# A change to a kernel

A Trainium2 kernel in Tile for eight cores. Each change is traced through the code before it is run; then its result is given, and at the end why.

## The inputs

From the reference program:

~~~python
D_MODEL = 1024
BATCH = 1
SEQ = 1024
DEPTH = 1
PLE_DIM = 256
GDN_HEADS = 4
GDN_HEAD_DIM = 128
GDN_WIDTH = GDN_HEADS * GDN_HEAD_DIM
GDN_CONV = 4
GDN_CHUNK = 64
SB_HEADS = 8
SB_HEAD_DIM = 64
SB_WIDTH = SB_HEADS * SB_HEAD_DIM
SB_BLOCK = 128
D_MIX = GDN_WIDTH + SB_WIDTH
IN_COLS = 4 * GDN_WIDTH + 2 * GDN_HEADS + 3 * SB_WIDTH
N_GROUPS = 8
EXPERTS_PER_GROUP = 8
N_EXPERTS = N_GROUPS * EXPERTS_PER_GROUP
TOP_K = 2
D_EXPERT = D_MODEL // 4
MOE_BLOCK = 128
EPS = 1e-6
kernel_name = 'hybrid_gdn_stickbreak_hmoe_block'
_drawn_inputs = setup_float32
def setup_float32(seed: int = 0) -> dict:
    key = jax.random.key(0)
    ks = jax.random.split(key, 22)
    f32 = jnp.float32
    def normal(k, shape, scale):
        return jax.random.normal(k, shape, f32) * scale
    def gain(k, shape):
        return 1.0 + 0.02 * jax.random.normal(k, shape, f32)
    return {
        'x': normal(ks[0], (BATCH, SEQ, D_MODEL), 1.0),
        'p': normal(ks[1], (DEPTH, BATCH, SEQ, PLE_DIM), 1.0),
        'ln_mix': gain(ks[2], (DEPTH, D_MODEL)),
        'w_in': normal(ks[3], (DEPTH, D_MODEL, IN_COLS), D_MODEL ** -0.5),
        'conv_w': normal(ks[4], (DEPTH, GDN_CONV, 3 * GDN_WIDTH), GDN_CONV ** -0.5),
        'a_log': jnp.log(jax.random.uniform(ks[5], (DEPTH, GDN_HEADS), f32, 1.0, 16.0)),
        'dt_bias': normal(ks[6], (DEPTH, GDN_HEADS), 0.1),
        'gdn_norm_w': gain(ks[7], (DEPTH, GDN_HEAD_DIM)),
        'sb_norm_w': gain(ks[8], (DEPTH, SB_HEAD_DIM)),
        'w_out': normal(ks[9], (DEPTH, D_MIX, D_MODEL), D_MIX ** -0.5),
        'ln_moe': gain(ks[10], (DEPTH, D_MODEL)),
        'w_router_group': normal(ks[11], (DEPTH, D_MODEL, N_GROUPS), D_MODEL ** -0.5),
        'b_router_group': normal(ks[12], (DEPTH, N_GROUPS), 0.01),
        'w_router_expert': normal(ks[13], (DEPTH, D_MODEL, N_EXPERTS), D_MODEL ** -0.5),
        'b_router_expert': normal(ks[14], (DEPTH, N_EXPERTS), 0.01),
        'w_expert_gate': normal(ks[15], (DEPTH, N_EXPERTS, D_MODEL, D_EXPERT), D_MODEL ** -0.5),
        'w_expert_up': normal(ks[16], (DEPTH, N_EXPERTS, D_MODEL, D_EXPERT), D_MODEL ** -0.5),
        'w_expert_down': normal(ks[17], (DEPTH, N_EXPERTS, D_EXPERT, D_MODEL), D_EXPERT ** -0.5),
        'ln_ple': gain(ks[18], (DEPTH, D_MODEL)),
        'w_ple_gate': normal(ks[19], (DEPTH, D_MODEL, D_MODEL), D_MODEL ** -0.5),
        'w_ple_proj': normal(ks[20], (DEPTH, PLE_DIM, D_MODEL), PLE_DIM ** -0.5),
        'ln_final': gain(ks[21], (D_MODEL,)),
    }
def setup_float32(seed=0):
    import zlib
    import numpy as np
    out = dict(_drawn_inputs(seed))
    spreads = {}
    factors = {'a_log': 5.089,
     'dt_bias': 8.0,
     'gdn_norm_w': 5.471,
     'sb_norm_w': 3.176,
     'ln_moe': 3.077,
     'b_router_group': 6.598,
     'b_router_expert': 6.183,
     'ln_ple': 8.0,
     'ln_final': 2.748}
    for name, (base, spread) in spreads.items():
        noise = np.random.default_rng([zlib.crc32(name.encode()), seed]).standard_normal(out[name].shape)
        drawn = base * np.exp(spread * noise) if base else spread * noise
        out[name] = jnp.asarray(drawn.astype(out[name].dtype))
    for name, factor in factors.items():
        out[name] = (out[name] * factor).astype(out[name].dtype)
    return out
def setup_inputs():
    return {k: jnp.asarray(v).astype(jnp.bfloat16) for k, v in setup_float32(0).items()}
~~~

## The kernel

This version passes the check below. Parts that the changes do not touch are left out, as marked.

~~~python
import ml_dtypes
import numpy as np
import concourse.bass as bass
from concourse import mybir
from concourse.libnrt import PhysicalAddress, get_dma_mask_from_physical, logical_to_physical_core_id
F32 = mybir.dt.float32
F32R = mybir.dt.float32r
BF = mybir.dt.bfloat16
FP = mybir.dt.float16
I32 = mybir.dt.int32
U32 = mybir.dt.uint32
A = mybir.ActivationFunctionType
OP = mybir.AluOpType
AX = mybir.AxisListType
GROUPS = [list(range(8))]
P = 128
C = 192
# ... lines 18 to 23 left out
POOL = [mybir.EngineType.Pool]
# ... lines 25 to 31 left out
def _route(arm, rank):
    phys = logical_to_physical_core_id(arm.logical - arm.logical % 8 + rank, arm.node_id_4)
    return PhysicalAddress.from_phys(phys, node_id=arm.node_id_4)
def _engines(mask):
    return bin(mask).count("1")
def _send_all(tc, cc, sem, outs, sends):
    for arm in tc.SwitchCoreId(POOL, n=128):
        me = arm.logical % 8
        for rank, dst, src in sends(me):
            to = _route(arm, rank)
            cc.remote_dma(
                dst,
                src,
                remote_sem=sem,
                pid=to.pnc,
                routing_id=to.rid,
                dma_engine_mask=get_dma_mask_from_physical(arm.pa.phys, to.phys),
            )
        total = 0
        for s in range(8):
            n = sum(1 for rank, _, _ in sends(s) if rank == me)
            total += n * _engines(get_dma_mask_from_physical(_route(arm, s).phys, arm.pa.phys))
        if total:
            cc.wait_inc(sem, total, acquire=outs)
def _send_fused(tc, cc, sem, outs, sends):
# ... lines 57 to 61 left out
    for arm in tc.SwitchCoreId(POOL, n=128):
        me = arm.logical % 8
        pieces = {}
        for rank, dst, src in sends(me):
            to = _route(arm, rank)
            pieces.setdefault(masks(arm, me, rank), []).append(([src], [bass.Dst(dst, rid=to.rid, pnc=to.pnc, write_sem=sem.sem)]))
        cc.remote_dma_fused([bass.RemoteDMATransfer(dma_engine_mask=m, pieces=p) for m, p in pieces.items()])
# ... lines 69 to 72 left out
        if total:
            cc.wait_inc(sem, total, acquire=outs)
def _constants():
# ... lines 76 to 103 left out
    pid = np.zeros((8, P, 2), np.float32)
# ... lines 105 to 107 left out
def kernel(tc, ins, outs):
# ... lines 109 to 112 left out
    mm = nc.tensor.matmul
    act = nc.scalar.activation
    tt = nc.vector.tensor_tensor
    stt = nc.vector.scalar_tensor_tensor
    ts = nc.vector.tensor_scalar
# ... lines 118 to 121 left out
    pid = nc.sync.partition_id()
# ... lines 123 to 128 left out
    def after(later, earlier):
        tc.add_manual_dep(
# ... lines 131 to 133 left out
            reason="table order",
# ... lines 135 to 137 left out
        r.append(act(o, o, A.Exp, scale=-0.5))
# ... lines 139 to 149 left out
    with es:
        cp = es.enter_context(tc.tile_pool(name="consts", bufs=1))
        carry = es.enter_context(tc.tile_pool(name="carry", bufs=1))
        pa = ExitStack()
        early = ExitStack()
        sm = pa.enter_context(tc.tile_pool(name="sm", bufs=1))
        ring = pa.enter_context(tc.tile_pool(name="ring", bufs=2))
        b3 = pa.enter_context(tc.tile_pool(name="b3", bufs=3))
# ... lines 158 to 168 left out
        def one(nm, dt=F32, w=512):
# ... lines 170 to 197 left out
        nc.sync.dma_start(out=cwb[0:64, 0, :], in_=conv[:, bass.ds(pid * 64, 64)].rearrange("t c -> c t"))
        nc.sync.dma_start(out=cwb[64:128, 0, :], in_=conv[:, bass.ds(pid * 64 + 512, 64)].rearrange("t c -> c t"))
        nc.sync.dma_start(out=cwb[0:64, 1, :], in_=conv[:, bass.ds(pid * 64 + 1024, 64)].rearrange("t c -> c t"))
        pidt = carry.tile([P, 2], F32, name="pidt")
        nc.sync.dma_start(out=pidt[:], in_=pidc[bass.ds(pid, 1), :, :].rearrange("o p c -> (o p) c"))
        hv = sm.tile([P, 2], BF, name="hv")
        nc.sync.dma_start(out=hv[:, 0:1], in_=ins["a_log"][0, bass.ds(h, 1)].partition_broadcast(P))
        nc.sync.dma_start(out=hv[:, 1:2], in_=ins["dt_bias"][0, bass.ds(h, 1)].partition_broadcast(P))
# ... lines 206 to 210 left out
        wload(nc.sync, 128, pid * 64 + 1024, 64)
        wload(nc.sync, 192, pid * 64 + 3080, 64)
        wload(nc.sync, 256, pid * 64 + 2056, 64)
        wload(nc.sync, 320, pid * 64 + 2568, 64)
# ... lines 215 to 217 left out
        nc.sync.dma_start(out=nw[:, 0:128], in_=ins["gdn_norm_w"][0, :].partition_broadcast(P))
        nc.sync.dma_start(out=nw[:, 128:192], in_=ins["sb_norm_w"][0, :].partition_broadcast(P))
        xo = carry.tile([P, 1024], BF, name="xo", tag="xo")
        nc.sync.dma_start(out=xo[:], in_=x[bass.ds(pid * 128, P), :])
        cb2 = cp.tile([P, C + 9 * P + 32], BF, name="cb2")
        nc.sync.dma_start(out=cb2[:], in_=bfc[:, 4 * P :])
        wr = carry.tile([P, 8, 72], BF, name="wr", tag="wr")
        nc.sync.dma_start(out=wr[:, :, 0:8], in_=ins["w_router_group"][0, :, :].rearrange("(k p) n -> p k n", p=P))
        nc.sync.dma_start(out=wr[:, :, 8:72], in_=ins["w_router_expert"][0, :, :].rearrange("(k p) n -> p k n", p=P))
        br = carry.tile([P, 72], BF, name="br")
        nc.sync.dma_start(out=br[:, 0:8], in_=ins["b_router_group"][0, :].partition_broadcast(P))
        nc.sync.dma_start(out=br[:, 8:72], in_=ins["b_router_expert"][0, :].partition_broadcast(P))
        lns = carry.tile([P, 3, 8], BF, name="lns")
        for i, nm in enumerate(("ln_moe", "ln_ple")):
            nc.sync.dma_start(out=lns[:, i, :], in_=ins[nm][0, :].rearrange("(k p) -> p k", p=P))
        nc.sync.dma_start(out=lns[:, 2, :], in_=ins["ln_final"][:].rearrange("(k p) -> p k", p=P))
# ... lines 234 to 237 left out
        iotaC = cb2[:, 0:C]
        sel = [cb2[0:16, C + e * P : C + (e + 1) * P] for e in range(9)]
        iota8 = cb2[:, C + 9 * P + 24 : C + 9 * P + 32]
        wgu = [None] * 8
        wdn = [None] * 8
        def load_expert(pool, e):
            if pool is None:
                wf = wo[:].rearrange("p a b -> p (a b)")
# ... lines 246 to 250 left out
            nc.sync.dma_start(out=g[:, :, 0:256], in_=ins["w_expert_gate"][0, e, :, :].rearrange("(k p) n -> p k n", p=P))
            nc.sync.dma_start(out=g[:, :, 256:512], in_=ins["w_expert_up"][0, e, :, :].rearrange("(k p) n -> p k n", p=P))
            nc.sync.dma_start(out=d[:, :, :], in_=ins["w_expert_down"][0, e, :, :].rearrange("(k p) n -> p k n", p=P))
# ... lines 254 to 258 left out
        def wsplit(eng, a, n, cpy):
            W32 = wa.tile([P, 8, n], F32, name=f"W32_{a}", tag=f"W32{a % 256 // 128}")
            eng.tensor_tensor(out=W32[:], in0=WA[:, :, a : a + n], in1=ln64[:].unsqueeze(2).to_broadcast([P, 8, n]), op=OP.mult)
# ... lines 262 to 265 left out
            eng.tensor_tensor(out=Wl[:, :, a : a + n], in0=W32[:], in1=Wh[:, :, a : a + n], op=OP.subtract)
# ... lines 267 to 279 left out
        def row_scales(half):
# ... lines 281 to 285 left out
            tt(out=rhl[:, 1, s], in0=rs[:, s], in1=rhl[:, 0, s], op=OP.subtract)
            rbp = one(f"rbp{half}")
            for b in range(4):
                for i in range(2):
                    mm(rbp[:, b * P : (b + 1) * P], lhsT=rhl[:, i, 4 * half + b : 4 * half + b + 1].to_broadcast([P, P]), rhs=id16, start=i == 0, stop=i == 1)
# ... lines 291 to 294 left out
        for k in range(8):
            act(Wh[:, k, 0:P], WA[:, k, 0:P], A.Copy, scale=ln64[:, k : k + 1])
            stt(out=Wl[:, k, 0:P], in0=WA[:, k, 0:P], scalar=ln64[:, k : k + 1], in1=Wh[:, k, 0:P], op0=OP.mult, op1=OP.subtract)
# ... lines 298 to 313 left out
        def conv_half(j, n, np_):
# ... lines 315 to 317 left out
            for i in range(1, 4):
                stt(out=y[0:np_, o : o + 512], in0=u[0:np_, o + i : o + i + 512], scalar=cwf[0:np_, j, i : i + 1], in1=y[0:np_, o : o + 512], op0=OP.mult, op1=OP.add)
            silus.append(act(y[0:np_, o : o + 512], y[0:np_, o : o + 512], A.Silu))
# ... lines 321 to 335 left out
        cc = pa.enter_context(
            tc.collective(replica_groups=GROUPS, shared_outs=[Qr[:], Kr[:], Vr[:], Sr[:], recvS[:], recvG[:]], sems=5)
        )
        def half_to_pair(dst, src, a):
            def sends(me):
                o = 64 * (me % 2)
                return [(r, dst[o : o + 64, :], src[a : a + 64, 512 * (r % 2) : 512 * (r % 2) + 512]) for r in (me ^ 1, me)]
            return sends
        sq_, sk_ = half_to_pair(Qr, ys[0], 0), half_to_pair(Kr, ys[0], 64)
        _send_all(tc, cc, cc.sems[0], [Qr[:], Kr[:]], lambda me: sk_(me)[:1] + sq_(me)[:1] + sk_(me)[1:] + sq_(me)[1:])
        rsoh = sm.tile([P, 4], F32, name="rsoh")
        tt(out=rsoh[:], in0=rs[:, 4:8], in1=rs[:, 0:4], op=OP.subtract)
        stt(out=rsoh[:], in0=rsoh[:], scalar=pidt[:, 1:2], in1=rs[:, 0:4], op0=OP.mult, op1=OP.add)
        nc.vector.tensor_scalar_mul(out=rsoh[:], in0=rsoh[:], scalar1=1.0 / 64)
        TM = sm.tile([P, 4, 130], F32, name="TM")
        for b in range(4):
            ps = sml(f"tm{b}", F32, 130)
            for k in range(8):
                for W, hl in ((Wh, 0), (Wl, 1)):
                    mm(ps[:], lhsT=xT[:, k, bass.ds(todd * 512 + b * P, P)], rhs=W[:, k, 384:514], start=(k == 0 and hl == 0), stop=(k == 7 and hl == 1))
# ... lines 356 to 359 left out
        def expo(o, i, f=A.Exp, **kw):
            r = act(o, i, f, **kw)
            after(r, tables)
            exps.append(r)
# ... lines 364 to 372 left out
        ts(out=ta[:], in0=TM[:, :, 129], scalar1=dtb[:], scalar2=None, op0=OP.add)
# ... lines 374 to 378 left out
        stt(out=g[:], in0=ta[:], scalar=0.0, in1=tn[:], op0=OP.max, op1=OP.add)
        ts(out=g[:], in0=g[:], scalar1=ea[:], scalar2=-1.0, op0=OP.mult, op1=OP.mult)
# ... lines 381 to 388 left out
        tt(out=glm[:], in0=gc[:, 4:8], in1=gc[:, 0:4], op=OP.subtract)
        expo(glm[:], glm[:])
        bg = sm.tile([P, 4], F32, name="bg")
        tt(out=bg[:], in0=beta[:], in1=egc[:, 0:4], op=OP.mult)
        def bc4(ap):
            return ap.unsqueeze(1).to_broadcast([P, 4, P])
# ... lines 395 to 399 left out
        for j, src in ((1, Kr), (0, Qr)):
            sq = t2(f"sq{j}", "Bq", F32R)
            act(sq[:], src[:], A.Square)
# ... lines 403 to 408 left out
            stt(out=kn[:], in0=src[:], scalar=128.0**-0.5 if j == 0 else 1.0, in1=rn[:], op0=OP.mult, op1=OP.mult)
            nrm.append(kn)
# ... lines 411 to 414 left out
        for b in range(4):
            mm(gbp[:, b * P : (b + 1) * P], lhsT=g[:, b : b + 1].to_broadcast([P, P]), rhs=Ucum, start=True, stop=True)
        DT = t2("DT", "F")
        for b in range(4):
            ts(out=DT[:, b * P : (b + 1) * P], in0=gbp[:, b * P : (b + 1) * P], scalar1=gc[:, b : b + 1], scalar2=0.0, op0=OP.subtract, op1=OP.min)
# ... lines 420 to 422 left out
        tt(out=v4(DT), in0=v4(DT), in1=bc4(smask), op=OP.mult)
        bhl = sm.tile([P, 2, 4], FP, name="bhl")
        nc.vector.tensor_copy(out=bhl[:, 0, :], in_=beta[:])
        tt(out=bhl[:, 1, :], in0=beta[:], in1=bhl[:, 0, :], op=OP.subtract)
        bbp = sml("bbp")
        for b in range(4):
            for i in range(2):
                mm(bbp[:, b * P : (b + 1) * P], lhsT=bhl[:, i, b : b + 1].to_broadcast([P, P]), rhs=id16, start=i == 0, stop=i == 1)
        Bm = t2("Bm", "A")
        tt(out=Bm[:], in0=bbp[:], in1=DT[:], op=OP.mult)
        DTi = t2("DTi", "G")
        nc.gpsimd.tensor_tensor(out=v4(DTi), in0=v4(DT), in1=bc4(id32), op=OP.add)
# ... lines 435 to 439 left out
        tt(out=LT[:], in0=kkp[:], in1=Bm[:], op=OP.mult)
# ... lines 441 to 443 left out
        for nm, tag, lvs in (("LTa", "kbv", (1, 2, 3, 4)), ("LTc", "Wc", (5, 6))):
            t = sm.tile([P, len(lvs), 512], FP, name=nm, tag=tag)
            for i, lv in enumerate(lvs):
                LTb[lv] = t[:, i, :]
        XT = t1("XT0")
        tt(out=v4(XT), in0=v4(LTh), in1=bc4(MT[0]), op=OP.mult)
        tt(out=v4(XT), in0=bc4(id16), in1=v4(XT), op=OP.subtract)
# ... lines 451 to 458 left out
        for lv in range(1, 7):
# ... lines 460 to 475 left out
            tt(out=Xn[:], in0=zp[:], in1=X[:], op=OP.add)
# ... lines 477 to 480 left out
        tt(out=LTl[:], in0=LT[:], in1=LTh[:], op=OP.subtract)
        ix = t2("ix", "A")
        tt(out=v4(ix), in0=bc4(id16), in1=v4(X), op=OP.subtract)
# ... lines 484 to 489 left out
        tt(out=R1[:], in0=ix[:], in1=rp[:], op=OP.subtract)
# ... lines 491 to 495 left out
        tt(out=TT[:], in0=rt[:], in1=XT[:], op=OP.add)
# ... lines 497 to 505 left out
        silus.append(act(sz[:], TM[:, :, 0:128], A.Silu))
# ... lines 507 to 509 left out
        _send_all(tc, cc, cc.sems[1], [Vr[:]], half_to_pair(Vr, ys[1], 0))
# ... lines 511 to 516 left out
        for b in range(4):
            s = slice(b * P, (b + 1) * P)
            act(kbv[:, b * 256 : b * 256 + 128], ktp[:, s], A.Copy, scale=bg[:, b : b + 1])
            ts(out=kd[:, s], in0=ktp[:, s], scalar1=glm[:, b : b + 1], scalar2=None, op0=OP.mult)
# ... lines 521 to 525 left out
        tt(out=qkd[:], in0=kqp[:], in1=DTi[:], op=OP.mult)
# ... lines 527 to 555 left out
        for b in range(4):
            s = slice(b * P, (b + 1) * P)
            stt(out=AT[:, s], in0=id32, scalar=egc[:, 4 + b : 5 + b], in1=ap_[:, s], op0=OP.mult, op1=OP.subtract)
        def step(nm, b, S):
            ps = sml(f"{nm}p{b}", F32, 128)
            s = slice(b * P, (b + 1) * P)
            mm(ps[:], lhsT=AT[:, s], rhs=S, start=True, stop=True)
            Sn = sm.tile([P, P], F32, name=f"{nm}{b}")
            tt(out=Sn[:], in0=ps[:], in1=Bs[:, s], op=OP.add)
            return Sn
        S = Bs[:, 0:P]
        for b in range(1, 4):
            S4 = step("Sz", b, S)
            S = S4[:]
        _send_all(tc, cc, cc.sems[2], [Sr[:]], lambda me: [(me ^ 1, Sr[:], S4[:])])
# ... lines 571 to 574 left out
        tt(out=GT[:], in0=qg[:], in1=gp_[:], op=OP.subtract)
# ... lines 576 to 580 left out
        ts(out=S0[:], in0=Sr[:], scalar1=pidt[:, 1:2], scalar2=None, op0=OP.mult)
        S = S0[:]
        for b in range(4):
            s = slice(b * P, (b + 1) * P)
            mm(ot[:, s], lhsT=GT[:, s], rhs=S, start=False, stop=True, skip_group_check=True)
            if b < 3:
                Sn = step("S", b, S)
                S = Sn[:]
# ... lines 589 to 593 left out
        tt(out=og[:], in0=ot[:], in1=sz[:].rearrange("p b c -> p (b c)"), op=OP.mult)
# ... lines 595 to 598 left out
        ts(out=nwf[:, 0:128], in0=nw[:, 0:128], scalar1=1.0, scalar2=None, op0=OP.mult)
        ts(out=nwf[:, 128:192], in0=nw[:, 128:192], scalar1=1.0, scalar2=None, op0=OP.mult)
        mg = t2("mg", "Bq")
        for b in range(4):
            s = slice(b * P, (b + 1) * P)
            stt(out=mg[:, s], in0=og[:, s], scalar=ro[:, b : b + 1], in1=nwf[:, 0:128], op0=OP.mult, op1=OP.mult)
# ... lines 605 to 610 left out
        tt(out=sendG[:, :, 128:256], in0=v4(gtp), in1=sendG[:, :, 0:128], op=OP.subtract)
# ... lines 612 to 615 left out
        for n in range(2):
# ... lines 617 to 621 left out
            stt(out=Qs[64:128, s], in0=qk[0:64, :], scalar=0.125, in1=Qs[0:64, s], op0=OP.mult, op1=OP.subtract)
            act(Kh[64:128, s], qk[64:128, :], A.Copy)
            act(Kh[0:64, s], qk[64:128, :], A.Copy)
            tt(out=Kl[64:128, s], in0=qk[64:128, :], in1=Kh[64:128, s], op=OP.subtract)
            nc.gpsimd.tensor_copy(out=Kl[0:64, s], in_=Kl[64:128, s])
        dv = sm.tile([P, 1024], F32, name="dv", tag="u0")
        tt(out=dv[64:128, :], in0=us[1][64:128, 2:1026], in1=us[1][64:128, 3:1027], op=OP.subtract)
# ... lines 629 to 636 left out
        early.close()
        pbs = ExitStack()
        pb = pbs.enter_context(tc.tile_pool(name="pb", bufs=1, side="right", reuse_waits="tile"))
        wo = pb.tile([P, 8, 1024], BF, name="wo")
        nc.sync.dma_start(out=wo[:], in_=ins["w_out"][0, :, :].rearrange("(k p) n -> p k n", p=P))
        pb1 = pbs.enter_context(tc.tile_pool(name="pb1", bufs=1, side="right", reuse_waits="tile"))
        for e in range(NPRE):
            load_expert(pb1, e)
        osb = [sm.tile([P, 4, 64], F32, name=f"osb{i}", tag=t) for i, t in enumerate(("TM", "rbc"))]
        sigs = []
        Rs = {}
        def sticks(b):
            L = P * (b + 1)
# ... lines 650 to 658 left out
            sigs.append(act(sg[:, :L], ps[:, :L], A.Sigmoid, scale=-1.0))
            for e in silus + exps:
                after(sigs[-1], e)
            R = b3.tile([P, 1024], F32, name=f"R{b}", tag="R") if b > 3 else sm.tile([P, L], F32, name=f"R{b}", tag=("onr", "LTl", "u1", "y1")[b])
            nc.vector.tensor_tensor_scan(out=R[:, 0:L][:, ::-1], data0=sg[:, 0:L][:, ::-1], data1=sg[:, 0:L][:, ::-1], initial=1.0, op0=OP.mult, op1=OP.min)
            Rs[b] = R
        def values(b):
            L = P * (b + 1)
            R = Rs[b]
            wtp2 = big(f"wtp{b}")
            for j in range(b + 1):
                nc.tensor.transpose(wtp2[:, j * P : (j + 1) * P], R[:, j * P : (j + 1) * P], id32)
# ... lines 671 to 677 left out
            po = (one if b > 2 else sml)(f"po{b}", F32, 64)
# ... lines 679 to 690 left out
        for i in range(2):
            tt(out=ms[:, 4 * i : 4 * i + 4, :], in0=osb[i][:], in1=ro[:, 4 + 4 * i : 8 + 4 * i].unsqueeze(2).to_broadcast([P, 4, 64]), op=OP.mult)
        stp = one("stp")
# ... lines 694 to 696 left out
        tt(out=sendS[:, :, 128:256], in0=v4(stp), in1=sendS[:, :, 0:128], op=OP.subtract)
        def rot(me):
            return [(me + d) % 8 for d in range(8)]
        _send_all(
            tc,
            cc,
            cc.sems[3],
            [recvG[:]],
            lambda me: [(d, recvG[:, me // 2, :], sendG[:, d % 4, :]) for d in rot(me) if d // 4 == me % 2],
        )
        _send_fused(
            tc,
            cc,
            cc.sems[4],
            [recvS[:]],
            lambda me: [
                (d, recvS[64 * (me % 2) : 64 * (me % 2) + 64, me // 2, :], sendS[64 * (d % 2) : 64 * (d % 2) + 64, d // 2, :])
                for d in rot(me)
# ... lines 715 to 718 left out
        for src, off in ((recvG, 0), (recvS, 4)):
            for _ in range(4 if off else 0):
                mm(wm[:], lhsT=id16, rhs=sendS[:, :, 0:128], start=True, stop=True)
            for n in range(2):
                for r in range(4):
                    for hl in range(2):
                        i = mm(
                            xp1[n][:],
                            lhsT=src[:, r, hl * 128 : hl * 128 + 128],
                            rhs=wo[:, off + r, n * 512 : n * 512 + 512],
# ... lines 729 to 732 left out
        pa.close()
        lnf = carry.tile([P, 3, 8], F32, name="lnf")
        nc.vector.tensor_copy(out=lnf[:], in_=lns[:])
        xap = es.enter_context(tc.tile_pool(name="xap", bufs=1, reuse_waits="tile"))
        pb = pbs.enter_context(tc.tile_pool(name="pb2", bufs=1, side="right", reuse_waits="tile"))
        def gated(gate, dst, src):
            nc.gpsimd.tensor_copy(out=dst[0:1, 0, 0:1], in_=gate)
            nc.sync.dma_start(out=dst, in_=src)
        def late_expert(e, gate, g=None, d=None):
            if g is None:
                g = pb.tile([P, 8, 512], BF, name=f"wgu{e}")[:]
                d = pb.tile([P, 2, 1024], BF, name=f"wdn{e}")[:]
            gated(gate, g[:, :, 0:256], ins["w_expert_gate"][0, e, :, :].rearrange("(k p) n -> p k n", p=P))
            gated(gate, g[:, :, 256:512], ins["w_expert_up"][0, e, :, :].rearrange("(k p) n -> p k n", p=P))
            gated(gate, d, ins["w_expert_down"][0, e, :, :].rearrange("(k p) n -> p k n", p=P))
            wgu[e], wdn[e] = g, d
        late_expert(5, recvS[0:1, 0, 0:1])
        payx = xap.tile([P, 1024], BF, name="payx", tag="payx")
        payc = xap.tile([P, 16], BF, name="payc")
        xall = xap.tile([P, 8, 1024], BF, name="xall")
# ... lines 753 to 759 stand in the diff
            wrh = rt_.tile([P, 8, 144], FP, name="wrh")
            wr32 = rt_.tile([P, 8, 72], F32, name="wr32")
            tt(out=wr32[:], in0=wr[:], in1=lnf[:, 0, :].unsqueeze(2).to_broadcast([P, 8, 72]), op=OP.mult)
            nc.vector.tensor_copy(out=wrh[:, :, 0:72], in_=wr32[:])
            tt(out=wrh[:, :, 72:144], in0=wr32[:], in1=wrh[:, :, 0:72], op=OP.subtract)
            x1 = rt_.tile([P, 1024], F32, name="x1")
            xh = rt_.tile([P, 1024], FP, name="xh")
            xl = rt_.tile([P, 1024], FP, name="xl")
            for n in range(2):
                s = slice(512 * n, 512 * n + 512)
                tt(out=x1[:, s], in0=xp1[n][:], in1=xo[:, s], op=OP.add)
# ... lines 771 to 774 left out
                tt(out=xl[:, s], in0=xtp[:], in1=xh[:, s], op=OP.subtract)
                act(payx[:, s], x1[:, s], A.Copy)
            dbg("x1", x1[:])
            n = ag.remote_dma_broadcast_einops(xall[:], payx[:], remote_sem=ag.sems[0], repeat="R p f -> S p R f")
            ag.wait_inc(ag.sems[0], n, acquire=[xall[:]])
# ... lines 780 to 794 left out
            stt(out=lg[:], in0=lp[:], scalar=r2[:], in1=br[:], op0=OP.mult, op1=OP.add)
            dbg("lg", lg[:])
            gm = rt_.tile([P, 8], F32, name="gm")
            gi = rt_.tile([P, 8], U32, name="gi")
# ... lines 799 to 802 left out
            ts(out=oh[:], in0=iota8, scalar1=gif[:], scalar2=None, op0=OP.is_equal)
            em = rt_.tile([P, 8, 8], F32, name="em")
            tt(out=em[:], in0=lg[:, 8:72].rearrange("p (g e) -> p g e", g=8), in1=oh[:].unsqueeze(2).to_broadcast([P, 8, 8]), op=OP.mult)
            el = rt_.tile([P, 8], F32, name="el")
            nc.vector.tensor_reduce(out=el[:], in_=em[:].rearrange("p g e -> p e g"), axis=AX.X, op=OP.add)
            em8 = rt_.tile([P, 8], F32, name="em8")
            ei8 = rt_.tile([P, 8], U32, name="ei8")
            nc.vector.max_with_indices(em8[:], ei8[:], el[:])
            dl = rt_.tile([P, 1], F32, name="dl")
            tt(out=dl[:], in0=em8[:, 1:2], in1=em8[:, 0:1], op=OP.subtract)
            ngm = rt_.tile([P, 1], F32, name="ngm")
            nc.vector.tensor_scalar_mul(out=ngm[:], in0=gm[:, 0:1], scalar1=-1.0)
            ge = rt_.tile([P, 8], F32, name="ge")
            gs = rt_.tile([P, 1], F32, name="gs")
            act(ge[:], lg[:, 0:8], A.Exp, bias=ngm[:], accum_out=gs[:])
            dle = act(dl[:], dl[:], A.Exp)
            eif = rt_.tile([P, 2], F32, name="eif")
            nc.vector.tensor_copy(out=eif[:], in_=ei8[:, 0:2])
            den = rt_.tile([P, 1], F32, name="den")
            stt(out=den[:], in0=dl[:], scalar=1.0, in1=gs[:], op0=OP.add, op1=OP.mult)
            gw = rt_.tile([P, 2], F32, name="gw")
            nc.vector.reciprocal(out=gw[:, 0:1], in_=den[:])
            tt(out=gw[:, 1:2], in0=gw[:, 0:1], in1=dl[:], op=OP.mult)
            o1 = rt_.tile([P, 8], F32, name="o1")
# ... lines 827 to 833 stand in the diff
        n = ag.remote_dma_broadcast_einops(call[:], payc[:], remote_sem=ag.sems[1], repeat="R p f -> S p R f")
        ag.wait_inc(ag.sems[1], n, acquire=[call[:]])
        ag_.close()
        silu_set = preload("silu_and_others", dle)
        gate = payc[0:1, 0:1]
        pt = pb.tile([P, 8, 256], BF, name="pt")
        gated(gate, pt[:], ins["p"][0, 0, :, :].rearrange("(b p) n -> p b n", p=P))
        pw = pb.tile([P, 2, 1024], BF, name="pw")
        gated(gate, pw[:], ins["w_ple_proj"][0, :, :].rearrange("(k p) n -> p k n", p=P))
        late_expert(6, gate)
        wf = wo[:].rearrange("p a b -> p (a b)")
        late_expert(7, gate, wf[:, 0:4096].rearrange("p (a b) -> p a b", a=8), wf[:, 4096:6144].rearrange("p (a b) -> p a b", a=2))
        pg = pb.tile([P, 8, 1024], BF, name="pg")
        gated(gate, pg[:], ins["w_ple_gate"][0, :, :].rearrange("(k p) n -> p k n", p=P))
        mo = pbs.enter_context(tc.tile_pool(name="mo", bufs=1, reuse_waits="tile"))
        mw = pbs.enter_context(tc.tile_pool(name="mw", bufs=2, reuse_waits="tile"))
        mp = pbs.enter_context(tc.tile_pool(name="mp", bufs=1, space=bass.MemoryType.PSUM, reuse_waits="tile"))
        mq = pbs.enter_context(tc.tile_pool(name="mq", bufs=2, space=bass.MemoryType.PSUM, reuse_waits="tile"))
# ... lines 852 to 855 left out
        m = mo.tile([P, 8], BF, name="m")
        mf = mo.tile([P, 8], F32, name="mf")
        mx = mo.tile([P, 8], BF, name="mx")
        pm = mo.tile([P, 8], F32, name="pm")
        ts(out=mf[:], in0=call[:, :, 9], scalar1=pidt[:, 0:1], scalar2=None, op0=OP.is_equal)
        nc.vector.tensor_copy(out=m[:], in_=mf[:])
        mi = mo.tile([P, 8], F32, name="mi")
        nc.vector.tensor_tensor_scan(out=mi[:], data0=mf[:], data1=mf[:], initial=0.0, op0=OP.add, op1=OP.max)
        tt(out=mx[:], in0=mi[:], in1=mf[:], op=OP.subtract)
        pos = acc(0, "pos", [P, 8])
        mm(pos[:], lhsT=sub, rhs=m[:], start=True, stop=False)
# ... lines 867 to 876 stand in the diff
            x8 = mo.tile([P, 8, 8], BF, name="x8")
            i8 = mo.tile([P, 8, 8], F32, name="i8")
            for g_ in range(8):
                ts(out=m8[:, g_, :], in0=call[:, :, 9], scalar1=float(g_), scalar2=None, op0=OP.is_equal)
                nc.vector.tensor_tensor_scan(out=i8[:, g_, :], data0=m8[:, g_, :], data1=m8[:, g_, :], initial=0.0, op0=OP.add, op1=OP.max)
            nc.vector.tensor_copy(out=m8b[:], in_=m8[:])
            tt(out=x8[:], in0=i8[:], in1=m8[:], op=OP.subtract)
            m8f = m8b[:].rearrange("p g b -> p (g b)")
            p8 = two("u", "p8", [P, 3, 64])
            mm(p8[:, 0, :], lhsT=sub, rhs=m8f, start=True, stop=False)
            mm(p8[:, 0, :], lhsT=oneb, rhs=x8[:].rearrange("p g b -> p (g b)"), start=False, stop=True)
# ... lines 888 to 894 stand in the diff
                    in0=m8b[:, :, b].unsqueeze(2).to_broadcast([P, 8, 8]),
                    in1=wp[:, b, :].unsqueeze(1).to_broadcast([P, 8, 8]),
                    op=OP.mult,
                )
            for b in range(8):
                mm(p8[:, 2, :], lhsT=oneb, rhs=ge[:, b, :, :].rearrange("p g e -> p (g e)"), start=b == 0, stop=b == 7)
            cs = mo.tile([P, 8], F32, name="cs")
            nc.vector.tensor_reduce(out=cs[:], in_=p8[:, 1, :].rearrange("p (g b) -> p g b", g=8), axis=AX.X, op=OP.add)
            mxc = mo.tile([P, 2], F32, name="mxc")
            nc.vector.tensor_reduce(out=mxc[:, 0:1], in_=cs[:], axis=AX.X, op=OP.max)
            nc.vector.tensor_reduce(out=mxc[:, 1:2], in_=p8[:, 2, :], axis=AX.X, op=OP.max)
            stt(out=mxi[:], in0=mxc[:, 1:2], scalar=float(C - CE), in1=mxc[:, 0:1], op0=OP.add, op1=OP.max)
            tt(out=i8[:], in0=m8[:], in1=p8[:, 0, :].rearrange("p (g b) -> p g b", g=8), op=OP.mult)
            sl = mo.tile([P, 8], F32, name="sl")
            nc.vector.tensor_reduce(out=sl[:], in_=i8[:].rearrange("p g b -> p b g"), axis=AX.X, op=OP.add)
# ... lines 910 to 919 stand in the diff
        r4 = mo.tile([P, 2], F32, name="r4")
# ... lines 921 to 926 stand in the diff
            nc.gpsimd.memset(Pm[:, :, C:], 0.0)
            nc.gpsimd.memset(xb[:, :, C:], 0.0)
            for b in range(8):
                eng = nc.vector
                eng.tensor_scalar(out=Pm[:, b, 0:C], in0=iotaC, scalar1=pm[:, b : b + 1], scalar2=mf[:, b : b + 1], op0=OP.is_equal, op1=OP.mult)
            more = then(Pm)
            for d0 in range(0, 8, 2):
# ... lines 934 to 940 stand in the diff
                    nc.vector.tensor_copy(out=xb[:, d0 : d0 + 2, 0:C], in_=xp[:])
            return Pm, xb, more
        def ple_pick(u, Pm):
# ... lines 944 to 950 stand in the diff
            for d0 in range(0, 8, 2):
                lp = acc((0, 3, 2, 0)[d0 // 2], f"pl{d0}{u}", [P, 2, C])
                for i in range(2):
                    d = d0 + i
                    for k in range(2):
                        mm(lp[:, i, :], lhsT=pw[:, k, d * P : (d + 1) * P], rhs=pc[:, k, :], start=k == 0, stop=k == 1)
                act(lph[:, d0 : d0 + 2, :], lp[:], A.Copy, scale=0.5)
            return lph
        def dense_experts(u, Pm, xb):
            gb = tile_("gb", u, [P, 9, C], BF, "hE")
            hc = tile_("hc", u, [P, 8, C], BF)
            gp = acc(0, f"gp{u}", [16, C])
            for b in range(8):
                mm(gp[:], lhsT=call[:, b, :], rhs=Pm[:, b, 0:C], start=b == 0, stop=b == 7)
# ... lines 965 to 971 left out
            for k in range(8):
                stt(out=hc[:, k, :], in0=xb[:, k, 0:C], scalar=lnf[:, 0, k : k + 1], in1=gb[:, 8, :], op0=OP.mult, op1=OP.mult)
            ple_pick(u, Pm)
            lph = ple_side(u)
            yb = [acc(i, f"y{i}{u}", [P, 2, C]) for i in range(4)]
            for e in range(8):
                gps = two("g", f"g{e}{u}")
                ups = two("u", f"u{e}{u}")
                for dst, off in ((gps, 0), (ups, 256)):
                    for i in range(2):
                        for k in range(8):
                            mm(dst[:, i, :], lhsT=wgu[e][:, k, off + i * P : off + (i + 1) * P], rhs=hc[:, k, :], start=k == 0, stop=k == 7)
                sg = mw.tile([P, 2, C], BF, name=f"sg{e}{u}", tag="sg")
                last = act(sg[:], gps[:], A.Silu)
                tt(out=sg[:], in0=sg[:], in1=gb[:, e, :].unsqueeze(1).to_broadcast([P, 2, C]), op=OP.mult)
                hd = mw.tile([P, 2, C], BF, name=f"hd{e}{u}", tag="hd")
                tt(out=hd[:], in0=ups[:], in1=sg[:], op=OP.mult)
                for d in range(8):
                    for k in range(2):
                        mm(yb[d // 2][:, d % 2, :], lhsT=wdn[e][:, k, d * P : (d + 1) * P], rhs=hd[:, k, :], start=e == 0 and k == 0 and d % 2 == 0, stop=e == 7 and k == 1, skip_group_check=True)
            return yb, last, lph
        def lists(Pm):
            gsp = acc(1, "gsp", [P, 2, 16])
            for j in range(2):
                for b in range(8):
# ... lines 997 to 1002 stand in the diff
            mm(ep[:, 0, :], lhsT=sub, rhs=mk[:, 0, :], start=True, stop=True)
            mm(ep[:, 1, :], lhsT=sub, rhs=mk[:, 1, :], start=True, stop=False)
            mm(ep[:, 1, :], lhsT=oneb, rhs=mk[:, 0, :], start=False, stop=True)
            em_ = mo.tile([P, 2, 8], BF, name="em2")
            stt(out=em_[:], in0=ep[:], scalar=1.0, in1=mk[:], op0=OP.add, op1=OP.mult)
            P2 = carry.tile([P, 2, 8, CE], BF, name="P2", tag="sendS")
            P2g = carry.tile([P, 2, 8, CE], BF, name="P2g", tag="sendG")
            for j in range(2):
                tt(
                    out=P2[:, j, :, :],
                    in0=iotaC[:, 1 : CE + 1].unsqueeze(1).to_broadcast([P, 8, CE]),
                    in1=em_[:, j, :].unsqueeze(2).to_broadcast([P, 8, CE]),
                    op=OP.is_equal,
                )
            for j in range(2):
                nc.gpsimd.tensor_tensor(out=P2g[:, j, :, :], in0=P2[:, j, :, :], in1=gs[:, j, 0:8].unsqueeze(2).to_broadcast([P, 8, CE]), op=OP.mult)
            return gs, P2, P2g
        def experts(u, Pm, xb, gs, P2, P2g):
            hct = [carry.tile([P, 1024], BF, name=f"hct{j}", tag=("recvS", "recvG")[j]) for j in range(2)]
            for j, (a, n) in enumerate(HALF):
# ... lines 1023 to 1025 left out
                if j:
                    act(hct[j][:], hp_[:], A.Copy, scale=gs[:, j, 8:9])
                else:
                    ts(out=hct[j][:], in0=hp_[:], scalar1=gs[:, j, 8:9], scalar2=None, op0=OP.mult)
            ple_pick(u, Pm)
            hE = tile_("hE", u, [P, 8, 8 * CE], BF)
            for k in range(8):
# ... lines 1033 to 1037 left out
                else:
                    hev = ts(out=hE[:, k, :], in0=ps[:], scalar1=lnf[:, 0, k : k + 1], scalar2=None, op0=OP.mult)
# ... lines 1040 to 1042 left out
            for j, (a, n) in enumerate(HALF):
# ... lines 1044 to 1049 left out
            for p_ in range(4):
# ... lines 1051 to 1073 left out
                if p_ == 1:
                    for k in range(8):
                        after(ts(out=pg[:, k, :], in0=pg[:, k, :], scalar1=lnf[:, 1, k : k + 1], scalar2=None, op0=OP.mult), hd_)
            return yb, last, lph
        mhalf = mo.tile([P, 1], F32, name="mhalf")
        nc.vector.memset(mhalf[:], -0.5)
        def ple(u, xb, yb, silu, lph):
# ... lines 1081 to 1083 left out
            xf = tile_("xf", u, [P, 8, 2 * P], BF, "Pm")
# ... lines 1085 to 1087 left out
            outc = tile_("outc", u, [P, 2, 1024], BF, "yE")
            pr = [slice(2 * i, 2 * i + 2) for i in range(4)]
            for i in range(4):
                tt(out=hp[:, pr[i], :], in0=yb[i][:], in1=xb[:, pr[i], 0:C], op=OP.add)
                act(sqn[:, pr[i], 0:C], hp[:, pr[i], :], A.Square)
            for i in range(4):
                nc.gpsimd.tensor_tensor(out=x2[:, pr[i], :], in0=hp[:, pr[i], :], in1=lph[:, pr[i], :], op=OP.add)
# ... lines 1095 to 1101 left out
            for d0 in range(0, 8, 2):
                s = slice(d0, d0 + 2)
                gp = two("ug"[d0 // 2 % 2], f"pg{d0}{u}")
                for i in range(2):
                    for k in range(8):
                        mm(gp[:, i, :], lhsT=pg[:, k, (d0 + i) * P : (d0 + i + 1) * P], rhs=hp[:, k, :], start=k == 0, stop=k == 7)
                z = mw.tile([P, 2, C], BF, name=f"pz{d0}{u}", tag="psz")
                tt(out=z[:], in0=gp[:], in1=r3[:].unsqueeze(1).to_broadcast([P, 2, C]), op=OP.mult)
                sg = mw.tile([P, 2, C], BF, name=f"psg{d0}{u}", tag="psg")
                tanhs.append(act(sg[:], z[:], A.Tanh, scale=0.5))
                after(tanhs[-1], tanh_set)
                t = mw.tile([P, 2, C], BF, name=f"pt{d0}{u}", tag="ptm")
                tt(out=t[:], in0=sg[:], in1=lph[:, s, :], op=OP.mult)
                tt(out=x2[:, s, :], in0=t[:], in1=x2[:, s, :], op=OP.add)
                act(sqn[:, s, 0:C], x2[:, s, :], A.Square)
                act(xf[:, d0, 0:C], x2[:, d0, :], A.Copy, scale=lnf[:, 2, d0 : d0 + 1])
                ts(out=xf[:, d0 + 1, 0:C], in0=x2[:, d0 + 1, :], scalar1=lnf[:, 2, d0 + 1 : d0 + 2], scalar2=None, op0=OP.mult)
                for j in range(2):
                    for i in range(2):
                        nc.tensor.transpose(otp[j][:, (d0 + i) * P : (d0 + i + 1) * P], xf[:, d0 + i, j * P : (j + 1) * P], idb)
            so = acc(1, f"so{u}", [P, 2])
            for j in range(2):
                for k in range(8):
                    mm(so[:, j : j + 1], lhsT=sqn[:, k, j * P : (j + 1) * P], rhs=oneb[:, 0:1], start=k == 0, stop=k == 7)
            ts(out=r4[:], in0=so[:], scalar1=1.0 / 1024, scalar2=1e-6, op0=OP.mult, op1=OP.add)
            nc.gpsimd.tensor_tensor(out=r4[:], in0=r4[:], in1=mhalf[:].to_broadcast([P, 2]), op=OP.pow)
            for j, (a, n) in enumerate(HALF):
                if j:
                    act(outc[0:n, j, :], otp[j][0:n, :], A.Copy, scale=r4[0:n, j : j + 1])
                else:
                    ts(out=outc[0:n, j, :], in0=otp[j][0:n, :], scalar1=r4[0:n, j : j + 1], scalar2=None, op0=OP.mult)
            return outc
# ... lines 1134 to 1147 stand in the diff
                at = mo.tile([P, n, 1024], BF, name=f"ot{t}{u}", tag=t)
                ots += [at[:, i, :] for i in range(n)]
            for b in range(8):
                nc.gpsimd.indirect_dma_start(
                    out=ots[b],
                    out_offset=None,
                    in_=buf[:, :],
# ... lines 1155 to 1163 stand in the diff
                outc = ple("s", xb, yb, last, lph)
                for j, (a, n) in enumerate(HALF):
                    nc.sync.dma_start(out=rows[bass.ds(it * C + a, n), :], in_=outc[0:n, j, :])
                nc.vector.tensor_scalar_add(out=pm[:], in0=pm[:], scalar1=-float(C))
            over = buf[8 * C : 8 * C + 8 * R2, :].rearrange("(r n) d -> r n d", r=8)
            with tc.collective(replica_groups=GROUPS, shared_outs=[over], sems=1) as cc:
                n = cc.remote_dma_broadcast_einops(over, rows[:, :], remote_sem=cc.sems[0], repeat="R n d -> S R n d")
                cc.wait_inc(cc.sems[0], n, acquire=[over])
            gather("s", idx)
        pbs.close()
~~~

## The check

Each version is built for the chip and then run in the instruction-level simulator with its race detector on. The run must end, and the outputs must be finite and agree with the reference within bounds. A version can fail by a data race, a semaphore race, a deadlock, NaN or inf, wrong values, a read of memory that it has not written, or a refusal by the build. The simulator fills memory that was never written with NaN and refuses most reads of bytes that still belong to an earlier tile. Tile gives a tile its slot at its first write; tiles of one tag take their slots in the order in which the code first writes them, while other ready work may be reordered; a deadlock over slots is found when the kernel is built. The race detector takes semaphore waits and drains, with what follows from them, as order. Queue order serves between TensorE's matmuls and transposes, except in the row-tile case below; on another engine it does not order a compute instruction's write after an earlier compute instruction's read, whatever the distance. It also counts as data races, when nothing orders them, two engines on one PSUM bank and 32-partition quadrant, reads included; two matmuls from different row tiles of one tiling mode into one bank and quadrant; and two Pool instructions in which different Q7 cores both read or both write the same 16 partitions, the cores being counted from each operand's start partition. A wait on an engine's compute instruction covers its earlier compute instructions. Most reads of SBUF or PSUM bytes last written under another tensor's name are refused, padding included.

## Change 1, to the kernel above

~~~diff
--- before.py
+++ after.py
@@ -753,7 +753,6 @@
         call = xap.tile([P, 8, 16], BF, name="call")
         buf = nc.dram_tensor("rowbuf", [8 * C + 8 * R2, 1024], BF)
         rows = nc.dram_tensor("myrows", [R2, 1024], BF)
-        nc.sync.dma_start(out=buf[0:1, :], in_=x[0:1, :])
         ag_ = ExitStack()
         ag = ag_.enter_context(tc.collective(replica_groups=GROUPS, shared_outs=[xall[:], call[:]], sems=2))
         with tc.tile_pool(name="rt", bufs=1, reuse_waits="tile") as rt_, tc.tile_pool(name="rtp", bufs=1, space=bass.MemoryType.PSUM, reuse_waits="tile") as rp_:
@@ -827,7 +826,10 @@
             o2 = rt_.tile([P, 8], F32, name="o2")
             ts(out=o1[:], in0=iota8, scalar1=eif[:, 0:1], scalar2=gw[:, 0:1], op0=OP.is_equal, op1=OP.mult)
             ts(out=o2[:], in0=iota8, scalar1=eif[:, 1:2], scalar2=gw[:, 1:2], op0=OP.is_equal, op1=OP.mult)
-            nc.vector.memset(payc[:, 10:16], 0.0)
+            nc.vector.tensor_copy(out=payc[:, 10:11], in_=cb2[:, C + 9 * P : C + 9 * P + 1])
+            nc.vector.tensor_copy(out=payc[:, 11:12], in_=pidt[:, 0:1])
+            nc.vector.memset(payc[:, 12:13], 1.0)
+            nc.vector.memset(payc[:, 13:16], 0.0)
             nc.vector.tensor_copy(out=payc[:, 8:9], in_=r2[:])
             nc.vector.tensor_copy(out=payc[:, 9:10], in_=gif[:])
             tt(out=payc[:, 0:8], in0=o1[:], in1=o2[:], op=OP.add)
@@ -867,10 +869,16 @@
         mm(pos[:], lhsT=oneb, rhs=mx[:], start=False, stop=True)
         nc.vector.tensor_copy(out=pm[:], in_=pos[:])
         idx = mo.tile([P, 8], I32, name="idx")
-        idx0 = mo.tile([P, 8], I32, name="idx0")
         mxi = mo.tile([P, 1], I32, name="mxi")
-        is0 = mo.tile([P, 1], F32, name="is0")
-        ts(out=is0[:], in0=pidt[:, 0:1], scalar1=0.0, scalar2=None, op0=OP.is_equal)
+        away = mo.tile([P, 1], F32, name="away")
+        notme = mo.tile([P, 1], F32, name="notme")
+        tk = mo.tile([P, 2], F32, name="tk")
+        im = mo.tile([P, 2], I32, name="im")
+        imo = mo.tile([P, 1], I32, name="imo")
+        iall = mo.tile([P, 12], I32, name="iall")
+        nc.vector.tensor_scalar_add(out=away[:], in0=cb2[:, C + 9 * P : C + 9 * P + 1], scalar1=2048.0)
+        ts(out=notme[:], in0=pidt[:, 0:1], scalar1=0.0, scalar2=None, op0=OP.is_gt)
+        nc.vector.tensor_copy(out=iall[:], in_=away[:].to_broadcast([P, 12]))
         def rows_of_tokens():
             m8 = mo.tile([P, 8, 8], F32, name="m8")
             m8b = mo.tile([P, 8, 8], BF, name="m8b")
@@ -888,7 +896,7 @@
             mm(p8[:, 1, :], lhsT=oneb, rhs=m8f, start=True, stop=True)
             wp = mo.tile([P, 8, 8], BF, name="wp")
             ts(out=wp[:], in0=call[:, :, 0:8], scalar1=0.0, scalar2=None, op0=OP.is_gt)
-            ge = xap.tile([P, 8, 8, 8], BF, name="ge8", tag="payx")
+            ge = mo.tile([P, 8, 8, 8], BF, name="ge8")
             for b in range(8):
                 tt(
                     out=ge[:, b, :, :],
@@ -910,10 +918,6 @@
             rw = mo.tile([P, 8], F32, name="rw")
             stt(out=rw[:], in0=call[:, :, 9], scalar=float(R2), in1=sl[:], op0=OP.mult, op1=OP.add)
             nc.vector.tensor_scalar_add(out=idx[:], in0=rw[:], scalar1=float(8 * C))
-            ok = mo.tile([P, 8], F32, name="ok")
-            ts(out=ok[:], in0=sl[:], scalar1=float(C), scalar2=is0[:], op0=OP.is_lt, op1=OP.mult)
-            stt(out=rw[:], in0=call[:, :, 9], scalar=float(C), in1=sl[:], op0=OP.mult, op1=OP.add)
-            tt(out=idx0[:], in0=rw[:], in1=ok[:], op=OP.mult)
         gT = mo.tile([16, C], BF, name="gT")
         pc = carry.tile([P, 2, C], BF, name="pc", tag="wr")
         r3 = mo.tile([P, C], F32, name="r3")
@@ -921,6 +925,7 @@
         HALF = ((0, 128), (128, C - 128))
         def tile_(nm, u, shape, dt, tag=None):
             return mo.tile(shape, dt, name=nm + u, tag=tag or nm)
+        held = {"x": xall, "p": pt}
         def select(u, then=lambda Pm: None):
             Pm = tile_("Pm", u, [P, 8, 2 * P], BF)
             xb = tile_("xb", u, [P, 8, 2 * P], BF)
@@ -934,7 +939,7 @@
                 xp = two("gu"[d0 // 2 % 2], f"xp{d0}{u}")
                 for i in range(2):
                     for b in range(8):
-                        mm(xp[:, i, :], lhsT=xall[:, b, (d0 + i) * P : (d0 + i + 1) * P], rhs=Pm[:, b, 0:C], start=b == 0, stop=b == 7)
+                        mm(xp[:, i, :], lhsT=held["x"][:, b, (d0 + i) * P : (d0 + i + 1) * P], rhs=Pm[:, b, 0:C], start=b == 0, stop=b == 7)
                 if d0 % 4 == 0:
                     act(xb[:, d0 : d0 + 2, 0:C], xp[:], A.Copy)
                 else:
@@ -944,7 +949,7 @@
             xp = acc(2, f"pxp{u}", [P, 2, C])
             for i in range(2):
                 for b in range(8):
-                    mm(xp[:, i, :], lhsT=pt[:, b, i * P : (i + 1) * P], rhs=Pm[:, b, 0:C], start=b == 0, stop=b == 7)
+                    mm(xp[:, i, :], lhsT=held["p"][:, b, i * P : (i + 1) * P], rhs=Pm[:, b, 0:C], start=b == 0, stop=b == 7)
             act(pc[:], xp[:], A.Copy)
         def ple_side(u):
             lph = tile_("lph", u, [P, 8, C], BF)
@@ -997,6 +1002,11 @@
                     mm(gsp[:, j, :], lhsT=Pm[:, b, j * P : (j + 1) * P], rhs=call[:, b, :], start=b == 0, stop=b == 7)
             gs = mo.tile([P, 2, 16], F32, name="gs2")
             nc.vector.tensor_copy(out=gs[:], in_=gsp[:])
+            for j in range(2):
+                ts(out=tk[:, j : j + 1], in0=gs[:, j, 11:12], scalar1=float(P), scalar2=gs[:, j, 10:11], op0=OP.mult, op1=OP.add)
+                tt(out=tk[:, j : j + 1], in0=tk[:, j : j + 1], in1=away[:], op=OP.subtract)
+                stt(out=im[:, j : j + 1], in0=tk[:, j : j + 1], scalar=gs[:, j, 12:13], in1=away[:], op0=OP.mult, op1=OP.add)
+            stt(out=imo[:], in0=notme[:], scalar=8192.0, in1=im[:, 0:1], op0=OP.mult, op1=OP.add)
             mk = mo.tile([P, 2, 8], BF, name="mk")
             ts(out=mk[:], in0=gs[:, :, 0:8], scalar1=0.0, scalar2=None, op0=OP.is_gt)
             ep = acc(2, "ep", [P, 2, 8])
@@ -1134,14 +1144,41 @@
         Pm, xb, more = select("", lists)
         yb, last, lph = experts("", Pm, xb, *more)
         outc = ple("", xb, yb, last, lph)
-        with tc.collective(replica_groups=GROUPS, shared_outs=[buf[:, :]], sems=1, alternate_barrier_sems=True) as cc:
-            _send_all(
-                tc,
-                cc,
-                cc.sems[0],
-                [buf[:, :]],
-                lambda me: [(0, buf[me * C + a : me * C + a + n, :], outc[0:n, j, :]) for j, (a, n) in enumerate(HALF)],
+        rec = xap.tile([P, 8, 1024], BF, name="rec", tag="xall")
+        rec2 = [wo[:, 6:8, :], pb.tile([P, 2, 1024], BF, name="rec2", tag="pt")[:]]
+        landing = [iall[:], rec[:], rec2[0], rec2[1]]
+        with tc.collective(replica_groups=GROUPS, shared_outs=landing, sems=3, alternate_barrier_sems=True) as cc:
+            for arm in tc.SwitchCoreId(POOL, n=128):
+                me = arm.logical % 8
+                to = _route(arm, 0)
+                o = 64 * (me % 2)
+                for sem, dst, src in (
+                    (cc.sems[0], iall[:, me : me + 1], im[:, 0:1]),
+                    (cc.sems[0], iall[o : o + 64, 8 + me // 2 : 9 + me // 2], im[0:64, 1:2]),
+                    (cc.sems[1], rec[:, me, :], outc[:, 0, :]),
+                    (cc.sems[2], rec2[me // 4][o : o + 64, me // 2 % 2, :], outc[0:64, 1, :]),
+                ):
+                    if me == 0 and sem is cc.sems[1]:
+                        continue
+                    cc.remote_dma(dst, src, remote_sem=sem, pid=to.pnc, routing_id=to.rid, dma_engine_mask=get_dma_mask_from_physical(arm.pa.phys, to.phys))
+                if me == 0:
+                    each = [_engines(get_dma_mask_from_physical(_route(arm, r).phys, arm.pa.phys)) for r in range(8)]
+                    cc.wait_inc(cc.sems[0], 2 * sum(each), acquire=landing[:1])
+                    cc.wait_inc(cc.sems[1], sum(each[1:]), acquire=landing[1:2])
+                    cc.wait_inc(cc.sems[2], sum(each), acquire=landing[2:])
+        def scatter(src, ix):
+            nc.gpsimd.indirect_dma_start(
+                out=out[:, :],
+                out_offset=bass.IndirectOffsetOnAxis(ap=ix.bitcast(U32), axis=0),
+                in_=src,
+                in_offset=None,
+                oob_is_err=False,
             )
+        scatter(outc[:, 0, :], imo[:])
+        for r in range(1, 8):
+            scatter(rec[:, r, :], iall[:, r : r + 1])
+        for r in range(4):
+            scatter(rec2[r // 2][:, r % 2, :], iall[:, 8 + r : 9 + r])
         def gather(u, ix):
             ots = []
             for t, n, _ in (("x2", 1, BF), ("hE", 4, BF), ("xb", 1, BF), ("hc", 1, BF), ("lph", 1, BF)):
@@ -1155,9 +1192,15 @@
                     in_offset=bass.IndirectOffsetOnAxis(ap=ix[:, b : b + 1].bitcast(U32), axis=0),
                 )
                 nc.sync.dma_start(out=out[b * P : (b + 1) * P, :], in_=ots[b])
-        gather("", idx0)
         mcnt = nc.values_load(mxi[0:1, 0:1], min_val=0, max_val=1024 + C)
         with tc.If(mcnt > C):
+            xagain = xap.tile([P, 8, 1024], BF, name="xagain", tag="xall")
+            pagain = pb.tile([P, 8, 256], BF, name="pagain", tag="pt")
+            held = {"x": xagain, "p": pagain}
+            nc.sync.dma_start(out=pagain[:], in_=ins["p"][0, 0, :, :].rearrange("(b p) n -> p b n", p=P))
+            with tc.collective(replica_groups=GROUPS, shared_outs=[xagain[:]], sems=1) as cc:
+                n = cc.remote_dma_broadcast_einops(xagain[:], payx[:], remote_sem=cc.sems[0], repeat="R p f -> S p R f")
+                cc.wait_inc(cc.sems[0], n, acquire=[xagain[:]])
             with tc.For_i(0, NSLOW) as it:
                 Pm, xb, _ = select("s")
                 yb, last, lph = dense_experts("s", Pm, xb)
~~~

### Trace

1. The hunks, in order.
- H1 drops the DMA of `x[0:1, :]` into `buf[0:1, :]`.
- H2 fills `payc` columns 10 to 12 with a `cb2` column, the core number and 1.0; 13 to 15 stay zero.
- H3 drops `idx0` and `is0`, adds `away`, `notme`, `tk`, `im`, `imo` and `iall`, and fills `iall`.
- H4 moves `ge8` from the `payx` tag to its own slot in `mo`.
- H5 drops `ok` and the `idx0` arithmetic.
- H6 to H8 route `select` and `ple_pick` through `held`.
- H9 computes `tk`, `im` and `imo` in `lists`.
- H10 replaces the send into DRAM `buf` by sends to core 0's `iall`, `rec` (tag `xall`) and `rec2` (`wo[:, 6:8, :]` and tag `pt`) with three semaphores, then scatters to `out`.
- H11 drops `gather("", idx0)` and reloads x and p inside the `If`.

2. H1: who else reads `buf` row 0? The only fast reader was `gather("", idx0)`, removed in H11. `gather("s", idx)` uses `idx` offset by `float(8 * C)` = 1536, which lies in `over`. The row has no reader left, so its removal closes.

3. H2: every column of `payc` has a writer: 0 to 7 by the `tt`, 8 `r2`, 9 `gif`, 10, 11, 12, and 13 to 15. bf16 holds 0 to 127 and 0 to 7 exactly, if the `cb2` column is the partition number. That column's constant is in left-out lines. The index lies inside the tile: width is C + 9P + 32 = 1376, column 1344, before `iota8` at 1368. The use with `+2048` and `* P` agrees with a partition number; its contents cannot be confirmed.

4. Do the new nonzero columns disturb other users of `call`? `lists` reads `gs[:, :, 0:8]` and `experts` reads `gs[:, j, 8:9]`; `wp` reads 0:8; masks read column 9. In `dense_experts`, `gp` takes all 16 rows and `sel` picks rows through 16-row blocks; blocks e = 0 to 8 name rows 0 to 8 by purpose, though their values are left out. All values are finite. Nothing printed breaks.

5. H3: `iall` gets `away` in all 12 columns, so an unsent entry is at least 2048, against 1024 rows of `out`. `notme` is 0 on core 0 and 1 elsewhere, given `pidt` column 0 as the core number, which the group mask `is_equal` uses as well. Operands are SBUF on VectorE, with fp32 arithmetic exact below 2^24.

6. H9 by hand. Token 5 of core 3 in slot 20: `gs[20, 0, 10:13]` is 5, 3, 1 because `Pm` is one-hot. `tk` = 3*128 + 5 = 389, minus `away`[20] = 2068 gives -1679; times 1 plus 2068 gives 389. An empty slot gives 0*(...) + 2068, out of range. For j = 1, slots 128 to 191 sit on partitions 0 to 63; columns from C on were zeroed by `memset(Pm[:, :, C:], 0.0)`. `imo` on core 0 equals `im[:, 0:1]`; elsewhere at least 8192. `im` is written once and not reused, so its remote reads have no later writer.

7. H4 and H11: `payx` must survive until the second broadcast. `ge8` no longer takes its slot, and no printed tile with tag `payx` follows. `ge8` costs 8*8*8*2 = 1024 B in `mo`; the pool total cannot be formed, and the other additions are tens of bytes.

8. H10, the slots. `rec` is [P, 8, 1024] bf16, as `xall`; `rec2[1]` is 4096 B, as `pt` at 8*256*2. Does anything read the old tiles afterwards? `select("s")` and `ple_pick("s")` follow the rebinding of `held`, a name of `kernel` which the closures look up when called. So the last printed reads of `xall` and `pt` precede `rec`. `wo[:, 6:8, :]` is flat 6144 to 8191, while expert 7 holds 0 to 6143; the output projection was its last user. The landing areas are free, and the collective's `shared_outs` names them.

9. H10, addresses. me = 0: `iall` column 0, `iall[0:64, 8]`, no `rec`, `rec2[0][0:64, 0]`. me = 3: column 3, `iall[64:128, 9]`, `rec[:, 3]`, `rec2[0][64:128, 1]`. me = 7: column 7, `iall[64:128, 11]`, `rec[:, 7]`, `rec2[1][64:128, 1]`. The scatter for r = 3 uses `rec2[1][:, 1]` with column 11, a match. No two senders share bytes. Core 0's first 128 rows come from `outc[:, 0, :]` with `imo`, so the missing `rec[:, 0]` is never read.

10. H10, counts. sems[0] gets two sends from each of 8 cores, and the wait is `2 * sum(each)`. sems[1] gets cores 1 to 7, and the wait is `sum(each[1:])`. sems[2] gets 8, and the wait is `sum(each)`. Each wait is the full total, the condition under which the Trainium skill (DMA: Bandwidth & Descriptors) says all data has landed; a partial count cannot pass. Only arm 0 waits, and only core 0 receives, as before with the send to rank 0.

11. Is there a hazard on `iall`, whose local fill precedes remote writes? The fill is an early tracked write to a tile listed in `shared_outs`, and the collective entry orders peers' writes behind it. The acquire covers `landing[:1]` before the index reads.

12. On cores 1 to 7 the scatters name `rec[:, r, :]`, which nobody fills there. Is that a read of foreign bytes? All their `iall` entries stay at `away`, at least 2048, so with `oob_is_err=False` no row is to be moved. Whether the simulator still touches the source of a skipped row is not printed, and the Trainium skill does not say. No `bounds_check` argument is given either; its default is builder behaviour. This stays an open risk. On core 0 all sources are written: 128 rows each of `rec[:, 1..7]`, and two 64-row halves of each `rec2` column.

13. Does the output on core 0 get every row? With `mcnt <= C` each token owns one slot below 192 of one group, so 1024 distinct rows are written across the 12 scatters. The skill warns that repeated indices in one scatter keep one writer; valid indices here are unique. The scatters all name `out[:, :]`, so their order is a tracked write dependency. On other cores `out` stays unwritten; formerly `is0` sent their rows to the filler row, so their results could not have matched the reference and cannot be what is compared.

14. H11: `mcnt` comes from sums over all groups in `call`, equal on every core, so all enter the `If` or none do. `xagain` and `pagain` follow `rec` and `rec2[1]` in their tags, after the scatters in code order, and the new collective's entry holds remote writes until the scatters have read `rec`. `rows` and `over` are unchanged. No slot cycle shows: each older tile has its last read before the newer one's first write.

15. Weighing: slots, addresses, counts and index arithmetic all close. The riskiest new access is the scatter of `rec[:, r, :]` on cores 1 to 7; it rests on `nc.vector.tensor_copy(out=iall[:], in_=away[:].to_broadcast([P, 12]))` putting every index out of range. The residue is a refused read there (G) or a space overflow. The forecast is a pass.

Verdict before the run: it passes the check (chance of passing: 62 in 100).

### Result

The version read memory that it had not written, or went out of bounds.

~~~text
concourse.bass_interp.WorkerFailure: Worker process crashed during simulation: 6 (exit code 1), 7 (exit code 1)
Worker 6 raised RuntimeError: Attempt to read data for sbuf tensor rec_4569 (id: 287) accessed memory that's potentially conflicting with
- xall_3524 (line 752, id: 188)
(The other workers' errors are in this exception's `raised`, and on stderr.)
~~~

## Trying a fix

Step 12 left this open. Workers 6 and 7 crashed; worker 6 names `rec_4569` against `xall_3524`: only core 0 receives `rec`, yet every core runs its scatters. `rec2[1]`, in tag `pt`, has the same slip. Both need a local write before the collective; `wo[:, 6:8, :]` already holds its own data.

~~~diff
--- before.py
+++ after.py
@@ -1147,4 +1147,6 @@
         rec = xap.tile([P, 8, 1024], BF, name="rec", tag="xall")
         rec2 = [wo[:, 6:8, :], pb.tile([P, 2, 1024], BF, name="rec2", tag="pt")[:]]
+        nc.gpsimd.memset(rec[:], 0.0)
+        nc.gpsimd.memset(rec2[1], 0.0)
         landing = [iall[:], rec[:], rec2[0], rec2[1]]
         with tc.collective(replica_groups=GROUPS, shared_outs=landing, sems=3, alternate_barrier_sems=True) as cc:
~~~

Each core now owns initialised bytes in both reused slots, so a scatter whose rows are all skipped still has a legal source. The memsets wait for the last readers of `xall` and `pt`, and the collective's entry should hold core 0's incoming writes behind them, as for `iall`. No space is added. The remaining risks are a race with those writes and the out-of-range indices without `bounds_check`, which the first fault may have hidden. Chance of passing: 77 in 100.

The patched version passed the check.

The run confirms that a local write of `rec` and `rec2[1]` on every core cures the refused read; it was not run on a chip. The two memsets were not tested apart, and the message names only `rec`, so the need for the second is inferred from the code. On core 0 the bytes they fill in the used slots are overwritten by the peers. On the other cores the zeros go to no row as long as the out-of-range indices are dropped, so there the patch only gives the checker a source that has been written under its own name. Running the scatters in core 0's arm alone is another place to mend, untried.

## Why change 1 failed

The rule that decides is the check's own: most reads of bytes that still belong to an earlier tile are refused. Nothing printed exempts a DMA source whose destination rows are all out of range, and `oob_is_err=False` did not spare it in the run.

Before the change, `is0` made every index of `idx0` zero on cores 1 to 7, so `gather("", idx0)` read only row 0 of `buf` there, and the removed DMA of `x[0:1, :]` had written that row on every core.

On a chip the stale bytes would go to no row if every out-of-range index is dropped, as the code intends. So likely only the checker objects; this was not run.

The trace in hindsight. Step 12 reached the place and left it as "an open risk". Step 15 rested that access on every index being out of range and forecast a pass, as if out-of-range indices spared the source. The removed line `nc.sync.dma_start(out=buf[0:1, :], in_=x[0:1, :])` was the clue: step 2 rightly found that the row has no reader left, but did not ask what gives the new source a value on every core.

Step 8 is right that the old tiles have no later printed reader and that `shared_outs` names the landing areas, but neither gives cores 1 to 7 a write of `rec` or `rec2[1]`. For those cores step 12 named only `rec`, and step 15's claim that the slots all close says nothing of a write of either tile there.

Step 10 treated `cc.wait_inc` as a wait; it only declares a coming count, and this core's later accesses of the buffers in `acquire=` wait for it. The totals stand. Step 11's claim that entry orders the peers' writes, and step 14's that entry holds them back, were asserted, not shown; the patched version keeps both arrangements and passed, but whether its run entered the `If`, on which step 14 bears, is not shown.

To carry over. When data is sent to one core but the code that consumes it runs on all cores, ask on each other core who writes the source tile under its new name; dropping the out-of-range destination rows does not make an unwritten source readable for this checker.
